# A change to a kernel

A Trainium2 kernel in Tile for eight cores. Each change is traced through the code before it is run; then its result is given, and at the end why.

## The inputs

From the reference program:

~~~python
D_MODEL = 1024
BATCH = 1
SEQ = 1024
DEPTH = 1
HEAD_DIM = 64
N_Q_HEADS = D_MODEL // HEAD_DIM
N_KV_HEADS = 2
GQA_GROUP = N_Q_HEADS // N_KV_HEADS
WINDOW = 128
ATTN_WIDTH = N_Q_HEADS * HEAD_DIM
KV_WIDTH = N_KV_HEADS * HEAD_DIM
N_BUCKETS = 32
MAX_DISTANCE = 128
SGU_WIDTH = D_MODEL
SGU_GROUPS = 8
SGU_GROUP_DIM = SGU_WIDTH // SGU_GROUPS
CHUNK = 128
N_BRANCHES = 2
EPS = 1e-6
NEG_INF = -1e30
SPLITS = (ATTN_WIDTH, KV_WIDTH, KV_WIDTH, ATTN_WIDTH, SGU_WIDTH, SGU_WIDTH, SGU_WIDTH, D_MODEL, D_MODEL)
IN_COLS = 2 * ATTN_WIDTH + 2 * KV_WIDTH + 3 * SGU_WIDTH + N_BRANCHES * D_MODEL
kernel_name = "hybrid_swa_sink_gmlp_gated_block"
_drawn_inputs = setup_float32
def setup_float32(seed: int = 0) -> dict:
    key = jax.random.key(0)
    ks = jax.random.split(key, 16)
    f32 = jnp.float32
    nrm = lambda k, shape, s: jax.random.normal(k, shape, f32) * s
    return {
        "x": nrm(ks[0], (BATCH, SEQ, D_MODEL), 1.0),
        "rel_bias": nrm(ks[1], (N_BUCKETS, N_Q_HEADS), 0.5),
        "pre_norm": 1.0 + nrm(ks[2], (DEPTH, D_MODEL), 0.05),
        "post_norm": 1.0 + nrm(ks[3], (DEPTH, D_MODEL), 0.05),
        "w_in": nrm(ks[4], (DEPTH, D_MODEL, IN_COLS), D_MODEL ** -0.5),
        "sinks": nrm(ks[5], (DEPTH, N_Q_HEADS), 0.5),
        "sgu_ln_g": 1.0 + nrm(ks[6], (DEPTH, SGU_WIDTH), 0.05),
        "sgu_ln_b": nrm(ks[7], (DEPTH, SGU_WIDTH), 0.02),
        "w_spatial": nrm(ks[8], (DEPTH, SGU_GROUPS, CHUNK, CHUNK), CHUNK ** -0.5),
        "b_spatial": 1.0 + nrm(ks[9], (DEPTH, SGU_GROUPS, CHUNK), 0.1),
        "w_branch_a": nrm(ks[10], (DEPTH, ATTN_WIDTH, D_MODEL), ATTN_WIDTH ** -0.5),
        "w_branch_b": nrm(ks[11], (DEPTH, SGU_WIDTH, D_MODEL), SGU_WIDTH ** -0.5),
        "w_out": nrm(ks[12], (DEPTH, D_MODEL, D_MODEL), D_MODEL ** -0.5),
    }
def setup_float32(seed=0):
    import zlib
    import numpy as np
    out = dict(_drawn_inputs(seed))
    spreads = {}
    factors = {'sinks': 8.0, 'sgu_ln_g': 2.929, 'sgu_ln_b': 7.314}
    for name, (base, spread) in spreads.items():
        noise = np.random.default_rng([zlib.crc32(name.encode()), seed]).standard_normal(out[name].shape)
        drawn = base * np.exp(spread * noise) if base else spread * noise
        out[name] = __import__('jax').numpy.asarray(drawn.astype(out[name].dtype))
    for name, factor in factors.items():
        out[name] = (out[name] * factor).astype(out[name].dtype)
    return out
def setup_inputs():
    return {k: jnp.asarray(v).astype(jnp.bfloat16) for k, v in setup_float32(0).items()}
~~~

## The kernel

This version passes the check below.

~~~python
import numpy as np
import ml_dtypes
import concourse.bass as bass
from concourse import mybir
from concourse.libnrt import (
    PhysicalAddress,
    get_dma_mask_from_physical,
    logical_to_physical_core_id,
)
BF = mybir.dt.bfloat16
F32 = mybir.dt.float32
ACT = mybir.ActivationFunctionType
ALU = mybir.AluOpType
EPS = 1e-6
NEG = -1e30
WINDOW = 128
N_BUCKETS = 32
MAX_DISTANCE = 128
ROWS = ("core_a", "core_b")
OFF_Q, OFF_K, OFF_V, OFF_GA, OFF_U, OFF_VB, OFF_GB, OFF_MA, OFF_MB = (
    0, 1024, 1152, 1280, 2304, 3328, 4352, 5376, 6400)
def input_shard_spec():
    return {
        "x": (None, ROWS, None),
        "rel_bias": (None, "hbm"),
        "sinks": (None, "hbm"),
        "sgu_ln_g": (None, "hbm"),
        "sgu_ln_b": (None, "hbm"),
        "w_spatial": (None, "hbm", None, None),
        "b_spatial": (None, "hbm", None),
        "w_branch_a": (None, None, "hbm"),
        "w_branch_b": (None, None, "hbm"),
    }
def _peer(arm, rank):
    base = arm.logical - arm.logical % 8
    phys = logical_to_physical_core_id(base + rank, arm.node_id_4)
    pa = PhysicalAddress.from_phys(phys, arm.node_id_4)
    return pa, get_dma_mask_from_physical(arm.pa.phys, phys)
def _mask_between(arm, src, dst):
    base = arm.logical - arm.logical % 8
    s = logical_to_physical_core_id(base + src, arm.node_id_4)
    d = logical_to_physical_core_id(base + dst, arm.node_id_4)
    return get_dma_mask_from_physical(s, d)
def _bucket(dist):
    max_exact = N_BUCKETS // 2
    large = max_exact + (np.log(np.maximum(dist, max_exact) / max_exact)
                         / np.log(MAX_DISTANCE / max_exact)
                         * (N_BUCKETS - max_exact)).astype(np.int32)
    large = np.minimum(large, N_BUCKETS - 1)
    return np.where(dist < max_exact, dist, large).astype(np.int32)
def _constants():
    bf = ml_dtypes.bfloat16
    t = np.arange(384)
    dist = 255 - t
    ok = (dist >= 0) & (dist < WINDOW)
    buck = _bucket(np.clip(dist, 0, None))
    onehot = np.zeros((33, 384), np.float32)
    onehot[buck[ok], t[ok]] = 1.0
    onehot[32, ~ok] = 1.0
    flags = np.zeros((8, 128), np.float32)
    flags[0:2] = NEG
    return onehot.astype(bf), flags
def kernel(tc, ins, outs):
    nc = tc.nc
    POOL, SP = mybir.EngineType.Pool, mybir.EngineType.SP
    PE, V, S, G = nc.tensor, nc.vector, nc.scalar, nc.gpsimd
    x, w_in, out = ins["x"], ins["w_in"], outs[0]
    onehot_np, flags_np = _constants()
    onehot_d = nc.inline_tensor(onehot_np, name="c_onehot")
    flags_d = nc.inline_tensor(flags_np, name="c_flags")
    scr = nc.dram_tensor("bias_scr", [8, 384], BF)
    pace_d = nc.dram_tensor("pace_scr", [16, 8], BF)
    pace_f = nc.dram_tensor("pace_scr_f", [16, 8], F32)
    tags = {"w_vb": "wA", "w_o": "wA", "w_q": "wB", "w_ba": "wB", "w_u": "wC", "w_mb": "wC"}
    with (
        tc.sbuf_pool(name="sb", bufs=1) as sb,
        tc.sbuf_pool(name="wk", bufs=2) as wk,
        tc.psum_pool(name="ps", bufs=8) as pp,
        tc.manual_schedule(),
    ):
        x_sb = sb.tile([128, 2, 1024], BF, name="x_sb")
        ident = sb.tile([128, 128], BF, name="ident")
        gTr = sb.tile([8, 128], BF, name="gTr")
        rel = sb.tile([128, 8], BF, name="rel")
        onehot = sb.tile([128, 384], BF, name="onehot")
        warm = sb.tile([128, 256], BF, name="warm")
        V.memset(warm[:], 0.0)
        V.memset(rel[:], 0.0)
        V.memset(rel[32:33, :], NEG)
        V.memset(onehot[:], 0.0)
        nc.sync.dma_start(out=x_sb[:, 0, 0:512], in_=x[0, 0:128, 0:512])
        nc.scalar.dma_start(out=x_sb[:, 0, 512:1024], in_=x[0, 0:128, 512:1024])
        nc.gpsimd.dma_start(out=gTr[:], in_=ins["pre_norm"][0, :].rearrange("(k p) -> k p", p=128))
        nc.scalar.dma_start(out=x_sb[:, 1, :], in_=x[0, 128:256, :])
        flip = sb.tile([128, 128], BF, name="flip")
        causal = sb.tile([128, 128], BF, name="causal")
        ones = sb.tile([128, 128], BF, name="ones")
        G.memset(ones[:], 1.0)
        G.affine_select(out=ident[:], in_=ones[:], pattern=[[1, 128]], base=0, channel_multiplier=-1,
                        compare_op=ALU.is_equal, fill=0.0)
        nc.gpsimd.dma_start(out=rel[0:32, :], in_=ins["rel_bias"][:, :])
        nc.gpsimd.dma_start(out=onehot[0:33, :], in_=onehot_d[:, :])
        G.affine_select(out=flip[:], in_=ones[:], pattern=[[1, 128]], base=-127, channel_multiplier=1,
                        compare_op=ALU.is_equal, fill=0.0)
        G.affine_select(out=causal[:], in_=ones[:], pattern=[[1, 128]], base=0, channel_multiplier=-1,
                        compare_op=ALU.is_ge, fill=0.0)
        pid = nc.sync.partition_id()
        half = nc.sync.snap(pid % 2)
        c512 = nc.sync.snap(half * 512)
        r512 = nc.sync.snap(512 - half * 512)
        w_src = w_in[0].rearrange("(k p) c -> p k c", p=128)
        def w_tile(name, width=512):
            return sb.tile([128, 8, width], BF, name=name, tag=tags.get(name, name))
        def load_k(t, off, chunks):
            n = 8 // chunks
            for i in range(chunks):
                nc.sync.dma_start(out=t[:, i * n:(i + 1) * n, :],
                                  in_=w_src[:, i * n:(i + 1) * n, bass.ds(half * 512 + off, 512)])
        def load_c(t, off, width=512, chunks=2, parts=None):
            n = width // chunks
            for i in parts or range(chunks):
                nc.sync.dma_start(out=t[:, :, i * n:(i + 1) * n],
                                  in_=w_src[:, :, bass.ds(half * width + off + i * n, n)])
        def load_rows(t, src):
            for j, off in ((0, c512), (1, r512)):
                nc.sync.dma_start(out=t[:, 4 * j:4 * j + 4, :],
                                  in_=src[0, bass.ds(off, 512), :].rearrange("(k p) c -> p k c", p=128))
        def load(name, shape, src, dtype=BF):
            t = sb.tile(shape, dtype, name=name)
            nc.sync.dma_start(out=t[:], in_=src)
            return t
        w_vb = w_tile("w_vb")
        load_k(w_vb, OFF_VB, 4)
        paces = []
        def pace(src):
            i = len(paces)
            paces.append(src)
            nc.sync.dma_start(out=(pace_f if src.dtype == F32 else pace_d)[i:i + 1, 0:src.shape[-1]], in_=src)
        w_ga, w_ma, w_bb = (w_tile(n) for n in ("w_ga", "w_ma", "w_bb"))
        brev = sb.tile([128, 8, 256], BF, name="brev")
        postg = sb.tile([128, 512], BF, name="postg")
        xr = sb.tile([128, 512], BF, name="xr")
        pgq = sb.tile([128, 256], BF, name="pgq")
        epst = sb.tile([128, 1], F32, name="epst")
        G.memset(epst[:], EPS)
        xr2 = sb.tile([128, 2, 256], BF, name="xr2")
        st_own = sb.tile([128, 2, 6], F32, name="st_own")
        st_rem = sb.tile([128, 2, 6], F32, name="st_rem")
        kv_own = sb.tile([128, 2, 192], BF, name="kv_own")
        kv_halo = sb.tile([128, 192], BF, name="kv_halo")
        V.memset(kv_halo[:], 0.0)
        gb_own = sb.tile([128, 4, 256], BF, name="gb_own")
        gb_rem = sb.tile([128, 4, 256], BF, name="gb_rem")
        ga_own = sb.tile([128, 4, 256], BF, name="ga_own")
        ga_rem = sb.tile([128, 4, 256], BF, name="ga_rem")
        blocks = ((0, 128), (128, 64), (192, 64))
        m_own = [sb.tile([128, 4, n] if i == 0 else [128, 2, 4, 32], BF, name=f"m_own{i}") for i, (_, n) in enumerate(blocks)]
        m_rem = [sb.tile([128, 4, n if i == 0 else 32], BF, name=f"m_rem{i}") for i, (_, n) in enumerate(blocks)]
        m_sel = [None] + [sb.tile([128, 4, 32], BF, name=f"m_sel{i}") for i in (1, 2)]
        ss_own = [sb.tile([128, 1], BF if i else F32, name=f"ss_own{i}") for i in range(3)]
        ss_rem = sb.tile([128, 1], F32, name="ss_rem")
        fin = [None] + [sb.tile([128, 256], BF, name=f"fin{i}") for i in (1, 2)]
        allr = [[sb.tile([128, 2, 1024], BF, name=f"allr0{h}") for h in range(2)]]
        for i in (1, 2):
            both = sb.tile([128, 2, 1024], BF, name=f"allr{i}")
            allr.append([both[64 * h:64 * h + 64] for h in range(2)])
        shared = [st_rem, kv_halo, gb_rem, ga_rem, *m_rem, ss_rem, *allr[0], *allr[1], *allr[2]]
        neghalf = sb.tile([128, 2], F32, name="neghalf")
        G.memset(neghalf[:], -0.5)
        scrap = sb.tile([128, 1], F32, name="scrap")
        def rsqrt_pool(dst, src, scale):
            G.tensor_scalar(dst, src, scale, EPS, ALU.mult, ALU.add)
            G.tensor_tensor(dst, dst, neghalf[:, 0:dst.shape[1]], ALU.pow)
        with tc.collective(replica_groups=[list(range(8))], shared_outs=[t[:] for t in shared], sems=10) as cc:
            s_kv, s_p, s_q, s_r, s_o = *cc.sems[0:4], cc.sems[4:10]
            s_st, s_gb, s_ga, s_s = s_p, s_q, s_r, s_q
            s_m = (s_p, s_p, s_r)
            def to_partner(dst, src, sem, first=None):
                for arm in tc.SwitchCoreId([POOL]):
                    if first:
                        first(arm)
                    pa, mask = _peer(arm, (arm.logical % 8) ^ 1)
                    cc.remote_dma(dst, src(1 - arm.logical % 2) if callable(src) else src, remote_sem=sem,
                                  pid=pa.pnc, routing_id=pa.rid, dma_engine_mask=mask)
                cc.wait_inc(sem, 16, acquire=[dst])
            S.activation(scrap[:], warm[:, 0:1], ACT.Gelu)
            wps = pp.tile([128, 512], F32, name="wps", tag="ps")
            for i in range(9):
                PE.matmul(wps[:, 0:256], lhsT=warm[:, 0:128], rhs=warm[:], start=True, stop=True)
            xT = sb.tile([128, 8, 256], BF, name="xT")
            ssq = sb.tile([128, 2], F32, name="ssq")
            rs = sb.tile([128, 2], F32, name="rs")
            diag = sb.tile([128, 2, 128], BF, name="diag")
            gT = sb.tile([128, 8], BF, name="gT")
            ext = sb.tile([8, 384], BF, name="ext")
            def bias_rows():
                eps_ = pp.tile([8, 384], F32, name="eps_", tag="ps")
                PE.matmul(eps_[:], lhsT=rel[:], rhs=onehot[:], start=True, stop=True)
                S.copy(ext[:], eps_[:])
            xps = {}
            for b in range(2):
                sq = wk.tile([128, 1024], BF, name="sq")
                S.activation(sq[:], x_sb[:, b, :], ACT.Square, accum_out=ssq[:, b:b + 1])
                for k4 in range(2):
                    ps = xps[k4, b] = pp.tile([128, 4, 128], BF, name="xps", tag="ps")
                    for k in range(4):
                        kk = 4 * k4 + k
                        PE.transpose(ps[:, k, :], x_sb[:, b, kk * 128:(kk + 1) * 128], ident[:])
                        if b == 0 and kk == 3:
                            gps = pp.tile([128, 8], BF, name="gps", tag="ps")
                            PE.transpose(gps[:], gTr[:], ident[0:8, 0:8])
                            V.tensor_copy(gT[:], gps[:])
            for b in range(2):
                for k4 in range(2):
                    V.tensor_tensor(xT[:, 4 * k4:4 * k4 + 4, b * 128:(b + 1) * 128], xps[k4, b][:],
                                    gT[:, 4 * k4:4 * k4 + 4].unsqueeze(2).to_broadcast([128, 4, 128]), ALU.mult)
            w_u = w_tile("w_u")
            w_kv = w_tile("w_kv", 128)
            w_q = w_tile("w_q")
            w_gb = w_tile("w_gb")
            for k in (0, 4):
                nc.sync.dma_start(out=w_u[:, k:k + 4, 0:256],
                                  in_=w_src[:, k:k + 4, bass.ds(half * 512 + OFF_U, 256)])
            for j, off in ((0, OFF_K), (1, OFF_V)):
                nc.sync.dma_start(out=w_kv[:, :, 64 * j:64 * j + 64], in_=w_src[:, :, bass.ds(half * 64 + off, 64)])
            rsqrt_pool(rs[:], ssq[:], 1.0 / 1024)
            for b in range(2):
                V.tensor_scalar(diag[:, b, :], ident[:], rs[:, b:b + 1], None, ALU.mult)
            rB = sb.tile([128, 256], BF, name="rB")
            hT = sb.tile([128, 8, 256], BF, name="hT")
            vps = [pp.tile([128, 512], F32, name="vps", tag="ps") for _ in range(2)]
            for k in range(0, 8, 2):
                for b in range(2):
                    for kk in (k, k + 1):
                        PE.matmul(vps[b][:], lhsT=xT[:, kk, b * 128:(b + 1) * 128], rhs=w_vb[:, kk, :],
                                  start=kk == 0, stop=kk == 7)
                    if k == 2 and b == 1:
                        bias_rows()
                    if k == 4 and b == 0:
                        rps = pp.tile([128, 256], F32, name="rps", tag="ps")
                        PE.matmul(rps[:], lhsT=ones[:], rhs=diag[:].rearrange("p b f -> p (b f)"),
                                  start=True, stop=True)
                        S.copy(rB[:], rps[:])
                        for k2 in range(0, 8, 2):
                            V.tensor_tensor(hT[:, k2:k2 + 2, :], xT[:, k2:k2 + 2, :],
                                            rB[:].unsqueeze(1).to_broadcast([128, 2, 256]), ALU.mult)
            nc.sync.dma_start(out=scr[:, :], in_=ext[:])
            load_c(w_q, OFF_Q, parts=(0,))
            for k in (0, 4):
                nc.sync.dma_start(out=w_u[:, k:k + 4, 256:512],
                                  in_=w_src[:, k:k + 4, bass.ds(half * 512 + OFF_U + 256, 256)])
            nc.sync.dma_start(out=brev[:], in_=bass.AP(scr, 0, [[1, 128], [384, 8], [1, 256]]))
            sinks = load("sinks", [128, 8], ins["sinks"][0, :].partition_broadcast(128))
            flag = load("flag", [128, 1], flags_d[bass.ds(pid, 1), :].rearrange("a p -> p a"), F32)
            vg = sb.tile([128, 2, 512], BF, name="vg")
            for b in range(2):
                S.activation(vg[:, b, :], vps[b][:], ACT.Gelu, scale=rs[:, b:b + 1])
                V.bn_stats(st_own[:, b, :], vg[:, b, :])
            def proj_pair(w, i, between=None):
                ps = pp.tile([128, 2, 256], F32, name="prj", tag="ps")
                for j in range(2):
                    c = 2 * i + j
                    for k in range(8):
                        PE.matmul(ps[:, j, :], lhsT=w[:, k, c * 128:(c + 1) * 128], rhs=hT[:, k, :],
                                  start=k == 0, stop=k == 7)
                    if j == 0 and between:
                        between()
                return ps
            to_partner(st_rem[:], st_own[:], s_st)
            def load_q1(k):
                nc.sync.dma_start(out=w_q[:, k:k + 4, 256:512],
                                  in_=w_src[:, k:k + 4, bass.ds(half * 512 + OFF_Q + 256, 256)])
            uT = sb.tile([128, 4, 256], BF, name="uT")
            def proj_u(i):
                ps = proj_pair(w_u, i)
                S.activation(uT[:, 2 * i:2 * i + 2, :], ps[:], ACT.Gelu)
            proj_u(0)
            kps = pp.tile([128, 256], F32, name="kps", tag="ps")
            for k in range(8):
                PE.matmul(kps[:], lhsT=w_kv[:, k, :], rhs=hT[:, k, :], start=k == 0, stop=k == 7)
            kvT = sb.tile([128, 2, 128], BF, name="kvT")
            S.copy(kvT[:], kps[:].rearrange("p (b f) -> p b f", b=2))
            for j in range(2):
                V.tensor_copy(kv_own[64 * j:64 * j + 64, :, 0:128], kps[0:64, :].rearrange("p (b f) -> p b f", b=2))
            vvps = pp.tile([128, 2, 128], BF, name="vvps", tag="ps")
            def turn_v():
                for b in range(2):
                    PE.transpose(vvps[:, b, :], kvT[:, b, :], ident[:])
                V.tensor_copy(kv_own[:, :, 128:192], vvps[:, :, 64:128])
            ps = proj_pair(w_q, 0, turn_v)
            load_q1(0)
            pace(kv_own[0:1, 1, 128:136])
            load_q1(4)
            lng = load("lng", [128, 512], ins["sgu_ln_g"][0, :].partition_broadcast(128))
            lnb = load("lnb", [128, 512], ins["sgu_ln_b"][0, :].partition_broadcast(128))
            load_c(w_ga, OFF_GA, parts=(0,))
            load_c(w_ga, OFF_GA, parts=(1,))
            for arm in tc.SwitchCoreId([POOL]):
                me = arm.logical % 8
                if me < 6:
                    pa, mask = _peer(arm, me + 2)
                    cc.remote_dma(kv_halo[:], kv_own[:, 1, :], remote_sem=s_kv, pid=pa.pnc, routing_id=pa.rid,
                                  dma_engine_mask=mask)
                if me >= 2:
                    cc.wait_inc(s_kv, bin(_mask_between(arm, me - 2, me)).count("1"), acquire=[kv_halo[:]])
            qT = sb.tile([128, 4, 256], BF, name="qT")
            S.activation(qT[:, 0:2, ::-1], ps[:], ACT.Copy, scale=0.125)
            wsp = load("wsp", [128, 4, 128], ins["w_spatial"][0].rearrange("g t s -> t g s"))
            bsrow = sb.tile([128, 2, 128], BF, name="bsrow")
            G.memset(bsrow[:], 0.0)
            for i in range(2):
                nc.sync.dma_start(out=bsrow[64 * i:64 * i + 1],
                                  in_=ins["b_spatial"][0, 2 * i:2 * i + 2, :].unsqueeze(0))
            load_c(w_gb, OFF_GB, parts=(0,))
            sinkf = sb.tile([128, 8], F32, name="sinkf")
            V.tensor_copy(sinkf[:], sinks[:])
            bias0 = sb.tile([128, 8, 256], BF, name="bias0")
            S.activation(bias0[:, :, 0:128], brev[:, :, 0:128], ACT.Identity, bias=flag[:])
            proj_u(1)
            S.activation(scrap[:], ones[:, 0:1], ACT.Exp)
            load_c(w_gb, OFF_GB, parts=(1,))
            mv = sb.tile([128, 2, 2], F32, name="mv")
            st = sb.tile([128, 2, 12], F32, name="st")
            V.tensor_copy(st[:, :, 0:6], st_own[:])
            V.tensor_copy(st[:, :, 6:12], st_rem[:])
            for b in range(2):
                V.bn_aggr(mv[:, b, :], st[:, b, :])
            lrs = sb.tile([128, 2], F32, name="lrs")
            rsqrt_pool(lrs[:], mv[:, :, 1], 1.0)
            vn = sb.tile([128, 2, 512], BF, name="vn")
            vc = sb.tile([128, 2, 512], BF, name="vc")
            G.tensor_copy(bias0[:, :, 128:256], brev[:, :, 128:256])
            for b in range(2):
                V.tensor_scalar(vc[:, b, :], vg[:, b, :], mv[:, b, 0:1], lrs[:, b:b + 1], ALU.subtract, ALU.mult)
            G.tensor_tensor(vc[:], vc[:], lng[:].unsqueeze(1).to_broadcast([128, 2, 512]), ALU.mult)
            G.tensor_tensor(vn[:], vc[:], lnb[:].unsqueeze(1).to_broadcast([128, 2, 512]), ALU.add)
            ug = sb.tile([128, 4, 256], BF, name="ug")
            sga = sb.tile([128, 4, 256], BF, name="sga")
            def gate_pe(w, i):
                ps = proj_pair(w, i)
                th = wk.tile([128, 2, 256], F32, name="th")
                return ps, th
            def gate_act(pair):
                S.activation(pair[1][:], pair[0][:], ACT.Tanh, scale=0.5)
            def gate_dve(pair, dst):
                V.scalar_tensor_tensor(dst, pair[1][:], 1.0, pair[0][:], ALU.add, ALU.mult)
            def gate_b_dve(pair, i):
                gt = wk.tile([128, 2, 256], BF, name="gt")
                gate_dve(pair, gt[:])
                V.tensor_tensor(ug[:, 2 * i:2 * i + 2, :], uT[:, 2 * i:2 * i + 2, :], gt[:], ALU.mult)
            scs = {}
            mx = sb.tile([128, 8, 2], F32, name="mx")
            nm = sb.tile([128, 8, 2], F32, name="nm")
            dn = sb.tile([128, 8, 2], F32, name="dn")
            es = sb.tile([128, 8, 2], F32, name="es")
            rr = sb.tile([128, 8, 2], F32, name="rr")
            probs = {}
            def scores(hp):
                pss = [pp.tile([128, 2, 256], F32, name="pss", tag="ps") for _ in range(2)]
                for n in (1, 0):
                    for kb in range(2):
                        for e in range(2):
                            lo = e * 64
                            if n == 0 and kb == 0:
                                rhs = kv_halo[lo:lo + 64, 0:128]
                            else:
                                rhs = kv_own[lo:lo + 64, n - 1 + kb, 0:128]
                            PE.matmul(pss[e][:, n, kb * 128:(kb + 1) * 128],
                                      lhsT=qT[lo:lo + 64, hp, (1 - n) * 128:(2 - n) * 128], rhs=rhs,
                                      start=True, stop=True)
                sc = scs[hp] = wk.tile([128, 2, 2, 256], F32, name="sc", bufs=3)
                return sc, pss
            def row_max(hp, sc, pss):
                hs = slice(2 * hp, 2 * hp + 2)
                for n in (1, 0):
                    for e in range(2):
                        h = 2 * hp + e
                        V.tensor_tensor_reduce(sc[:, e, n, :], pss[e][:, n, :], (bias0, brev)[n][:, h, :], 1.0,
                                               sinkf[:, h:h + 1], ALU.add, ALU.max, mx[:, h, n:n + 1])
                V.tensor_scalar(nm[:, hs, :], mx[:, hs, :], -1.0, None, ALU.mult)
                V.tensor_tensor(es[:, hs, :], nm[:, hs, :],
                                sinkf[:, hs].unsqueeze(2).to_broadcast([128, 2, 2]), ALU.add)
            def exps(hp):
                hs = slice(2 * hp, 2 * hp + 2)
                pr = probs[hp] = wk.tile([128, 4, 256], BF, name="pr")
                S.activation(es[:, hs, :], es[:, hs, :], ACT.Exp)
                for e in range(2):
                    h = 2 * hp + e
                    for n in range(2):
                        S.activation(pr[:, 2 * e + n, :], scs[hp][:, e, n, :], ACT.Exp,
                                     bias=nm[:, h, n:n + 1], accum_out=dn[:, h, n:n + 1])
            def normalise(hp):
                hs = slice(2 * hp, 2 * hp + 2)
                pr = probs[hp]
                pn = wk.tile([128, 4, 256], BF, name="pn")
                V.tensor_tensor(dn[:, hs, :], dn[:, hs, :], es[:, hs, :], ALU.add)
                V.reciprocal(rr[:, hs, :], dn[:, hs, :])
                for e in range(2):
                    for n in range(2):
                        V.tensor_scalar(pn[:, 2 * e + n, :], pr[:, 2 * e + n, :],
                                        rr[:, 2 * hp + e, n:n + 1], None, ALU.mult)
                probs[hp] = pn
            def transpose_p(hp):
                pT = wk.tile([128, 2, 2, 2, 2, 64], BF, name="pT")
                tps = [pp.tile([128, 2, 2, 2, 64], F32, name="tps", tag="ps") for _ in range(2)]
                for e in range(2):
                    for n in range(2):
                        for kb in range(2):
                            for j in range(2):
                                rows = slice(64 - 64 * j, 128 - 64 * j)
                                PE.matmul(tps[j][:, e, n, kb, :],
                                          lhsT=probs[hp][rows, 2 * e + n, kb * 128:(kb + 1) * 128],
                                          rhs=flip[rows, 64 * j:64 * j + 64], start=True, stop=True)
                for j in range(2):
                    S.copy(pT[:, j], tps[j][:])
                probs[hp] = pT
            def attend(hp):
                pT = probs[hp]
                ops_ = pp.tile([128, 256], F32, name="ops_", tag="ps")
                for n in range(2):
                    for kb in range(2):
                        vsrc = kv_halo[:, 128:192] if (n == 0 and kb == 0) else kv_own[:, n - 1 + kb, 128:192]
                        for e in range(2):
                            PE.matmul(ops_[e * 64:(e + 1) * 64, n * 128:(n + 1) * 128], lhsT=vsrc,
                                      rhs=pT[:, :, e, n, kb, :], start=kb == 0, stop=kb == 1)
                return lambda: V.tensor_tensor(ga_own[:, hp, :], ops_[:], sga[:, hp, :], ALU.mult)
            tA = sb.tile([128, 2, 4, 128], F32, name="tA")
            tB = sb.tile([128, 2, 4, 128], F32, name="tB")
            def merge_gate(w, t, b, between=None):
                ps = pp.tile([128, 4, 128], F32, name="mps", tag="ps")
                for c in range(4):
                    for k in range(8):
                        PE.matmul(ps[:, c, :], lhsT=w[:, k, c * 128:(c + 1) * 128],
                                  rhs=hT[:, k, b * 128:(b + 1) * 128], start=k == 0, stop=k == 7)
                    if c == 1 and between:
                        between()
                S.activation(t[:, b], ps[:], ACT.Tanh, scale=0.5)
            def half_sum(ps, w, src, r0, n, j, slots=(0, 1, 2, 3)):
                for c in range(4):
                    for k in range(4):
                        PE.matmul(ps[:, slots[c], :], lhsT=w[:, 4 * j + k, c * 128:(c + 1) * 128],
                                  rhs=src[:, k, r0:r0 + n], start=j == 0 and c == 0 and k == 0,
                                  stop=j == 1 and c == 3 and k == 3)
            def branch(w, own, rem, r0, n):
                ps = pp.tile([128, 4, n], F32, name="yps", tag="ps")
                half_sum(ps, w, own, r0, n, 0)
                half_sum(ps, w, rem, r0, n, 1)
                return ps
            def branch_b(i):
                r0, n = blocks[i]
                ls = slice(r0 % 128, r0 % 128 + n)
                ps = branch(w_bb, gb_own, gb_rem, r0, n)
                mb = wk.tile([128, 4, n], BF, name="mb", tag="mb")
                V.scalar_tensor_tensor(mb[:], tB[:, r0 // 128, :, ls], 1.0, ps[:], ALU.add, ALU.mult)
                return mb
            def branch_a(i, mb, first=None):
                r0, n = blocks[i]
                ls = slice(r0 % 128, r0 % 128 + n)
                ps = branch(w_ba, ga_own, ga_rem, r0, n)
                ma = wk.tile([128, 4, n], BF, name="ma", tag="ma")
                V.scalar_tensor_tensor(ma[:], tA[:, r0 // 128, :, ls], 1.0, ps[:], ALU.add, ALU.mult)
                if i == 0:
                    V.tensor_tensor(m_own[i][:], ma[:], mb[:], ALU.add)
                    to_partner(m_rem[i][:], m_own[i][:], s_m[i])
                else:
                    V.tensor_tensor(m_own[i][:], *(t[:].rearrange("p k (c r) -> p c k r", c=2) for t in (ma, mb)),
                                    ALU.add)
                    to_partner(m_rem[i][:], lambda c: m_own[i][:, c], s_m[i], first)
                    V.tensor_copy(m_sel[i][:].unsqueeze(1), m_own[i][:, bass.ds(half_v, 1)])
            ops = {}
            def square_sum(i, ps, width):
                sq = wk.tile([128, width], BF, name="osq", tag="osq")
                S.activation(sq[:], ps[:], ACT.Square, scale=0.25 / 32, accum_out=ss_own[i][:])
                to_partner(ss_rem[:], ss_own[i][:], s_s)
            def out_wide():
                ps = ops[0] = pp.tile([128, 512], F32, name="outps", tag="ps")
                for k in range(8):
                    src = m_own[0] if k < 4 else m_rem[0]
                    PE.matmul(ps[:], lhsT=src[:, k % 4, :], rhs=w_o[:, k, 0:512], start=k == 0, stop=k == 7)
                square_sum(0, ps, 512)
            def out_part(i, j):
                if j == 0:
                    ops[i] = pp.tile([128, 256], F32, name="outq", tag="ps")
                src = (m_sel, m_rem)[j][i]
                for k in range(4):
                    for q in range(4):
                        PE.matmul(ops[i][32 * q:32 * q + 32, :], lhsT=src[:, k, :],
                                  rhs=w_o[:, 4 * j + k, 256 * q:256 * q + 256],
                                  start=j == 0 and k == 0, stop=j == 1 and k == 3)
            def squares(i):
                sq = wk.tile([128, 256], BF, name="sq")
                with nc.allow_low_precision(reason="four bf16 partial sums, added in f32"):
                    S.activation(sq[:], ops[i][:], ACT.Square, scale=0.25 / 32, accum_out=ss_own[i][:])
            def total(i):
                tot = pp.tile([128, 1], F32, name="tot", tag="ps")
                PE.matmul(tot[:], lhsT=sel, rhs=ss_own[i][:], start=True, stop=True)
                return tot
            def finish_half(i, tot):
                og = wk.tile([128, 256], F32, name="ogq")
                V.scalar_tensor_tensor(og[:], ops[i][:], 0.25, pgq[:], ALU.mult, ALU.mult)
                sd = wk.tile([128, 1], F32, name="sd")
                S.activation(sd[:], tot[:], ACT.Sqrt, bias=epst[:])
                ors = wk.tile([128, 1], F32, name="ors")
                V.reciprocal(ors[:], sd[:])
                V.scalar_tensor_tensor(fin[i][:], og[:], ors[:], xr2[:, i - 1, :], ALU.mult, ALU.add)
            def finish_wide():
                og = wk.tile([128, 512], F32, name="og")
                V.scalar_tensor_tensor(og[:], ops[0][:], 0.25, postg[:], ALU.mult, ALU.mult)
                ors = wk.tile([128, 1], F32, name="ors0")
                se = wk.tile([128, 1], F32, name="se")
                G.tensor_scalar(se[:], ss_own[0][:], EPS, None, ALU.add)
                G.tensor_tensor(ors[:], se[:], ss_rem[:], ALU.add)
                G.tensor_tensor(ors[:], ors[:], neghalf[:, 0:1], ALU.pow)
                V.scalar_tensor_tensor(allr[0][0][:, 0, 0:512], og[:], ors[:], xr[:], ALU.mult, ALU.add)
            def send_wide(arm):
                me = arm.logical % 8
                if me:
                    pa, mask = _peer(arm, 0)
                    r, c = me >> 1, me & 1
                    cc.remote_dma(allr[0][r // 2][:, r % 2, c * 512:(c + 1) * 512], allr[0][0][:, 0, 0:512],
                                  remote_sem=s_o[r // 2],
                                  pid=pa.pnc, routing_id=pa.rid, dma_engine_mask=mask)
            def write_wide(r2):
                for arm in tc.SwitchCoreId([POOL, SP]):
                    if arm.logical % 8 == 0:
                        n = sum(bin(_mask_between(arm, s, 0)).count("1")
                                for s in range(max(1, 4 * r2), 4 * r2 + 4))
                        cc.wait_inc(s_o[r2], n, acquire=[allr[0][r2][:]])
                        nc.sync.dma_start(
                            out=out[0].rearrange("(r b p) f -> b p r f", b=2, p=128)[0, :, 2 * r2:2 * r2 + 2, :],
                            in_=allr[0][r2][:])
            def gather_halves():
                for arm in tc.SwitchCoreId([POOL]):
                    me = arm.logical % 8
                    if me == 0:
                        place_half(1, G)
                    else:
                        pa, mask = _peer(arm, 0)
                        for i in (1, 2):
                            for q in range(4):
                                col = 256 * (q ^ (2 * (me % 2)))
                                cc.remote_dma(allr[i][me // 4][32 * (me % 2):32 * (me % 2) + 32, me // 2 % 2, col:col + 256],
                                              fin[i][32 * q:32 * q + 32, :], remote_sem=s_o[2 * i + me // 4],
                                              pid=pa.pnc, routing_id=pa.rid, dma_engine_mask=mask)
            def place_half(i, engine):
                for q in range(4):
                    engine.tensor_copy(allr[i][0][0:32, 0, 256 * q:256 * q + 256], fin[i][32 * q:32 * q + 32, :])
            def write_half(i):
                for arm in tc.SwitchCoreId([POOL, SP]):
                    if arm.logical % 8 == 0:
                        dst = out[0].rearrange("(r b p) f -> b p r f", b=4, p=64)[i + 1]
                        for r2 in range(2):
                            n = sum(4 * bin(_mask_between(arm, s, 0)).count("1")
                                    for s in range(max(1, 4 * r2), 4 * r2 + 4))
                            cc.wait_inc(s_o[2 * i + r2], n, acquire=[allr[i][r2][:]])
                            nc.sync.dma_start(out=dst[:, 2 * r2:2 * r2 + 2], in_=allr[i][r2][:])
            def mix(after):
                mps = [pp.tile([128, 2, 2, 128], F32, name="mixps", tag="ps") for _ in range(2)]
                for i, ps in enumerate(mps):
                    rows = slice(64 * i, 64 * i + 64)
                    PE.matmul(ps[:], lhsT=ones[rows, :],
                              rhs=bsrow[rows].unsqueeze(2).to_broadcast([64, 2, 2, 128]), start=True, stop=False)
                for i, ps in enumerate(mps):
                    for j in range(2):
                        g = 2 * i + j
                        for n in range(2):
                            PE.matmul(ps[:, j, n, :], lhsT=vn[:, n, g * 128:(g + 1) * 128], rhs=wmT[:, g, :],
                                      start=False, stop=j == 1 and n == 1)
                for i, ps in enumerate(mps):
                    V.tensor_tensor(gb_own[:, 2 * i:2 * i + 2, :], ps[:].rearrange("p j n t -> p j (n t)"),
                                    ug[:, 2 * i:2 * i + 2, :], ALU.mult)
                after()
                to_partner(gb_rem[:], gb_own[:], s_gb)
            w_ba = w_tile("w_ba")
            w_mb = w_tile("w_mb")
            w_o = sb.tile([128, 8, 1024], BF, name="w_o")
            s0 = scores(0)
            s1 = scores(1)
            row_max(0, *s0)
            exps(0)
            row_max(1, *s1)
            psq = proj_pair(w_q, 1)
            ga0 = gate_pe(w_ga, 0)
            gate_act(ga0)
            load_c(w_mb, OFF_MB)
            exps(1)
            V.tensor_scalar(qT[:, 2:4, ::-1], psq[:], 0.125, None, ALU.mult)
            normalise(0)
            gate_dve(ga0, sga[:, 0:2, :])
            ga1 = gate_pe(w_ga, 1)
            gate_act(ga1)
            load_c(w_ma, OFF_MA)
            load_rows(w_bb, ins["w_branch_b"])
            s2 = scores(2)
            normalise(1)
            gate_dve(ga1, sga[:, 2:4, :])
            row_max(2, *s2)
            transpose_p(0)
            gb0 = gate_pe(w_gb, 0)
            gate_act(gb0)
            transpose_p(1)
            s3 = scores(3)
            wps2 = pp.tile([128, 4, 128], BF, name="wps2", tag="ps")
            for g in range(4):
                PE.transpose(wps2[:, g, :], wsp[:, g, :], ident[:])
            wmT = sb.tile([128, 4, 128], BF, name="wmT")
            V.tensor_tensor(wmT[:], wps2[:], causal[:].unsqueeze(1).to_broadcast([128, 4, 128]), ALU.mult)
            exps(2)
            row_max(3, *s3)
            normalise(2)
            gate_b_dve(gb0, 0)
            gb1 = gate_pe(w_gb, 1)
            load_rows(w_ba, ins["w_branch_a"])
            gate_act(gb1)
            exps(3)
            merge_gate(w_mb, tB, 0)
            attend(0)()
            gate1 = attend(1)
            normalise(3)
            gate_b_dve(gb1, 1)
            transpose_p(2)
            mix(gate1)
            merge_gate(w_ma, tA, 0, lambda: transpose_p(3))
            attend(2)()
            attend(3)()
            to_partner(ga_rem[:], ga_own[:], s_ga)
            pace(ga_own[0:1, 3, 0:8])
            for j, off in ((0, c512), (1, r512)):
                nc.sync.dma_start(out=w_o[:, 4 * j:4 * j + 4, 0:512], in_=ins["w_out"][
                    0, bass.ds(off, 512), bass.ds(c512, 512)].rearrange("(k p) c -> p k c", p=128))
            nc.sync.dma_start(out=postg[:], in_=ins["post_norm"][0, bass.ds(c512, 512)].partition_broadcast(128))
            nc.sync.dma_start(out=xr[:], in_=x[0, 0:128, bass.ds(c512, 512)])
            mb0 = branch_b(0)
            branch_a(0, mb0)
            pace(m_own[0][0:1, 0, 0:8])
            for j, off in ((0, c512), (1, r512)):
                nc.sync.dma_start(out=w_o[:, 4 * j:4 * j + 4, 512:1024], in_=ins["w_out"][
                    0, bass.ds(off, 512), bass.ds(r512, 512)].rearrange("(k p) c -> p k c", p=128))
            for q in range(4):
                col = (c512, r512)[q // 2] + 256 * (q % 2)
                nc.sync.dma_start(out=pgq[32 * q:32 * q + 32, :],
                                  in_=ins["post_norm"][0, bass.ds(col, 256)].partition_broadcast(32))
                nc.sync.dma_start(out=xr2[32 * q:32 * q + 32, :, :], in_=x[0, 128:256, bass.ds(col, 256)].rearrange(
                    "(i r) f -> r i f", i=2)[bass.ds(half * 32, 32)])
            merge_gate(w_mb, tB, 1)
            out_wide()
            pid_v = V.partition_id()
            half_v = V.snap(pid_v % 2)
            merge_gate(w_ma, tA, 1)
            sel = sb.tile([128, 4, 32], BF, name="sel")
            sel_f = sb.tile([128, 32], F32, name="sel_f")
            V.tensor_reduce(out=sel_f[:], in_=ident[:].rearrange("p (a j) -> p j a", a=4), op=ALU.add,
                            axis=mybir.AxisListType.X)
            V.tensor_copy(sel[:], sel_f[:].unsqueeze(1).to_broadcast([128, 4, 32]))
            sel = sel[:].rearrange("p a j -> p (a j)")
            S.activation(scrap[:], ones[:, 0:1], ACT.Sqrt)
            finish_wide()
            branch_a(1, branch_b(1), send_wide)
            branch_a(2, branch_b(2))
            pace(m_own[2][0:1, 0, 0, 0:8])
            write_wide(0)
            out_part(1, 0)
            out_part(1, 1)
            squares(1)
            write_wide(1)
            out_part(2, 0)
            t1 = total(1)
            finish_half(1, t1)
            out_part(2, 1)
            squares(2)
            t2 = total(2)
            finish_half(2, t2)
            gather_halves()
            place_half(2, V)
            write_half(1)
            write_half(2)
~~~

## The check

Each version is built for the chip and then run in the instruction-level simulator with its race detector on. The run must end, and the outputs must be finite and agree with the reference within bounds. A version can fail by a data race, a semaphore race, a deadlock, NaN or inf, wrong values, a read of memory that it has not written, or a refusal by the build. The simulator fills memory that was never written with NaN and refuses most reads of bytes that still belong to an earlier tile. Tile gives a tile its slot at its first write; tiles of one tag take their slots in the order in which the code first writes them, while other ready work may be reordered; a deadlock over slots is found when the kernel is built.

## Change 1, to the kernel above

~~~diff
--- before.py
+++ after.py
@@ -540,20 +540,22 @@
                             for q in range(4):
                                 col = 256 * (q ^ (2 * (me % 2)))
                                 cc.remote_dma(allr[i][me // 4][32 * (me % 2):32 * (me % 2) + 32, me // 2 % 2, col:col + 256],
-                                              fin[i][32 * q:32 * q + 32, :], remote_sem=s_o[2 * i + me // 4],
+                                              fin[i][32 * q:32 * q + 32, :], remote_sem=s_q if i == 1 and me == 1 else s_o[2 * i + me // 4],
                                               pid=pa.pnc, routing_id=pa.rid, dma_engine_mask=mask)
             def place_half(i, engine):
                 for q in range(4):
                     engine.tensor_copy(allr[i][0][0:32, 0, 256 * q:256 * q + 256], fin[i][32 * q:32 * q + 32, :])
-            def write_half(i):
+            def write_halves():
                 for arm in tc.SwitchCoreId([POOL, SP]):
                     if arm.logical % 8 == 0:
-                        dst = out[0].rearrange("(r b p) f -> b p r f", b=4, p=64)[i + 1]
-                        for r2 in range(2):
+                        for i, r0, r1, sem in ((1, 0, 1, s_q), (1, 1, 2, s_o[2]), (1, 2, 4, s_o[3]),
+                                               (2, 0, 2, s_o[4]), (2, 2, 4, s_o[5])):
                             n = sum(4 * bin(_mask_between(arm, s, 0)).count("1")
-                                    for s in range(max(1, 4 * r2), 4 * r2 + 4))
-                            cc.wait_inc(s_o[2 * i + r2], n, acquire=[allr[i][r2][:]])
-                            nc.sync.dma_start(out=dst[:, 2 * r2:2 * r2 + 2], in_=allr[i][r2][:])
+                                    for s in range(max(1, 2 * r0), 2 * r1))
+                            src = allr[i][r0 // 2][:, r0 % 2:r0 % 2 + r1 - r0]
+                            cc.wait_inc(sem, n, acquire=[src])
+                            dst = out[0].rearrange("(r b p) f -> b p r f", b=4, p=64)[i + 1]
+                            nc.sync.dma_start(out=dst[:, r0:r1], in_=src)
             def mix(after):
                 mps = [pp.tile([128, 2, 2, 128], F32, name="mixps", tag="ps") for _ in range(2)]
                 for i, ps in enumerate(mps):
@@ -672,5 +674,4 @@
             finish_half(2, t2)
             gather_halves()
             place_half(2, V)
-            write_half(1)
-            write_half(2)
+            write_halves()
~~~

### Trace

1. Diff, hunk by hunk.
   - `gather_halves`: the `remote_sem` of core 1's four block-1 sends changes from `s_o[2]` to `s_q`. Data, source and destination are unchanged.
   - `write_half(i)` becomes `write_halves()`: five wait-and-store pairs in one switch instead of four in two. It touches `s_q`, `s_o[2..5]`, `allr[1]`, `allr[2]` and `out`.
   - Tail: one call replaces `write_half(1)` and `write_half(2)`. No pool tag, PSUM bank or tile changes.

2. Semaphore map. `s_kv, s_p, s_q, s_r, s_o = *cc.sems[0:4], cc.sems[4:10]` gives `s_o` six entries, indices 0 to 5. The new tuples use `s_o[2]` to `s_o[5]`, all in range. `s_st, s_gb, s_ga, s_s = s_p, s_q, s_r, s_q` means `s_q` already carries two messages: `gb_rem` in `mix` and `ss_rem` in `square_sum`. `square_sum` is called only from `out_wide`, so there are two earlier waits of 16 on each core. On core 0, both earlier increments come from core 1, its partner (`^ 1`).

3. Counts on core 0, tuple by tuple, from `range(max(1, 2 * r0), 2 * r1)`.
   - (1,0,1,s_q): senders {1}. Core 1 sends four pieces (q = 0..3) for i = 1 with `s_q`. The wait is 4 times the bit count of the 1-to-0 mask, the same mask `_peer(arm, 0)` returns on core 1.
   - (1,1,2,s_o[2]): senders {2,3}. For i = 1, me = 2 or 3, `2 * i + me // 4` is 2. Core 1 no longer reaches it, and the count no longer includes it.
   - (1,2,4,s_o[3]): senders {4..7}; me // 4 = 1 gives index 3.
   - (2,0,2,s_o[4]): senders {1,2,3}. Core 1 with i = 2 fails `i == 1 and me == 1` and uses index 4.
   - (2,2,4,s_o[5]): senders {4..7}, index 5.
   Every increment sent to core 0 has exactly one wait that counts it, so no wait starves.

4. Bytes covered by each wait. The destination is `allr[i][me // 4][32 * (me % 2):..., me // 2 % 2, col:col + 256]`. Core 1: half 0, partitions 32:64, slot 0. Cores 2 and 3: half 0, slot 1, partitions 0:32 and 32:64. The `s_q` tuple's `src` is `allr[1][0][:, 0:1]`: slot 0, whose partitions 0:32 are written by `place_half(1, G)` on core 0 and 32:64 by core 1. For core 1 the columns are 256*(q^2) = 512, 768, 0, 256: all 1024 columns. The next `src` is `allr[1][0][:, 1:2]`, filled by cores 2 and 3. The third is `allr[1][1][:, 0:2]`, cores 4 to 7. Each store reads only what its own wait, or a core 0 copy, covers; nothing unwritten is read.

5. Shapes. `dst` is `[64, 4, 1024]` after indexing `[i + 1]`. `dst[:, 0:1]`, `dst[:, 1:2]` and `dst[:, 2:4]` match sources `[64,1,1024]`, `[64,1,1024]` and `[64,2,1024]`. `r0 // 2` and `r0 % 2` give (0,0), (0,1), (1,0), (0,0), (1,0). Rows r = 0, 1, 2-3 for i = 1 and 0-1, 2-3 for i = 2 cover the block once each. These are SBUF-to-DRAM copies with the partition in dim 0 only, issued from SP.

6. Can core 1's new increments on `s_q` satisfy core 0's earlier wait for `ss_rem`? This is the dangerous place: both come from core 1, and the Trainium skill's DMA page says two DMAs are not ordered by being issued on one queue. If core 1 could send `fin[1]` while core 0 still waits for the sum, the count could be met by the wrong bytes.
   The path to `fin[1]` on core 1: `finish_half(1, t1)` reads `ops[1]`, finished by `out_part(1, 1)`, whose `src` is `m_rem[1]`. Core 1 gets `m_rem[1]` only through its `s_m[1]` wait, fed by core 0's `to_partner(m_rem[1], ...)` in `branch_a(1, ...)`.
   On core 0, `m_own[1]` is written by a VectorE `tensor_tensor` in `branch_a(1)`. Under `tc.manual_schedule()` it stands after `finish_wide()`, whose last VectorE instruction reads `ors`. `ors` comes from `G.tensor_tensor(ors[:], se[:], ss_rem[:], ALU.add)`, which needs the `ss_rem` wait (`acquire=[dst]`).
   The Trainium skill's tensor-engine page describes VectorE as strict FIFO, and an instruction held on a wait holds those behind it. So core 0 passes its `ss_rem` wait, then produces `m_own[1]`, then sends it; only then can core 1 compute and send `fin[1]`. The question closes on `G.tensor_tensor(ors[:], se[:], ss_rem[:], ALU.add)`.

7. Could the `gb` increments be mixed in? `gb_rem` is consumed by core 0 in `branch_b(0)`, before `branch_a(0)` and `out_wide`. By step 6 `fin[1]` leaves later still. At the third wait, 16 + 16 have arrived and been waited for; the remainder can only be the four `fin[1]` messages.

8. Other cores' use of `s_q`. Only core 0 receives the new increments, since the destination is `_peer(arm, 0)`, and only core 0's arm has the third wait. Arms with differing waits already occur for `s_kv`, where only `me >= 2` waits. No later wait on `s_q` follows.

9. Can the stores race with remote writes still arriving? The slot-0 store of `allr[1][0]` may run while cores 2 and 3 write slot 1 of the same tile. Slots are 2048 bytes apart within a partition, with no shared byte. Block 2 lives in another tile. `place_half(1, G)` writes slot 0 before the wait and store in program order. `place_half(2, V)` still precedes the stores, as its call stands before `write_halves()`.

10. Deadlock. Core 0's waits run in the order `s_q`, `s_o[2]`, `s_o[3]`, `s_o[4]`, `s_o[5]`. The senders issue in `gather_halves` and need nothing from core 0 after `m_rem[2]` and earlier, sent before the first of these waits. Serial waits only delay. `write_wide` still uses `s_o[0]` and `s_o[1]`, untouched.

11. Build. `acquire=[src]` is now a slice of a shared tile rather than a whole one. How the collective helper treats a slice is not printed; the byte ranges themselves are right. Every new name (`sem`, `r0`, `r1`, `src`, `dst`) is set before use, with `src` set before the wait and `dst` before the DMA.

12. Weighing. No count, byte range or order is found wrong. The riskiest new access is the third message on `s_q`, closed by the dependence of core 0's `m_own[1]` on its own `ss_rem` read. The residue is the partial acquire. The forecast is a pass.

Verdict before the run: it passes the check (chance of passing: 85 in 100).

### Result

The version passed the check.

## Why change 1 passed

A near version failed with a semaphore race:

~~~text
concourse.bass_interp.WorkerRaceCondition: Worker process crashed during simulation: 1 (exit code 1)
Worker 1 raised bass_rust.SemaphoreRace: PE (I-11717) waits for semaphore $104 collective_3_88 >= 32, which can be met by core 1 (I-5479) (incremented it to 32) and also by core 1 (I-6375) (incremented it to 96): on hardware the wait may pass after either.
~~~

From that version to this one:

~~~diff
--- before.py
+++ after.py
@@ -541,5 +541,5 @@
                                 col = 256 * (q ^ (2 * (me % 2)))
                                 cc.remote_dma(allr[i][me // 4][32 * (me % 2):32 * (me % 2) + 32, me // 2 % 2, col:col + 256],
-                                              fin[i][32 * q:32 * q + 32, :], remote_sem=s_r if i == 1 and me == 1 else s_o[2 * i + me // 4],
+                                              fin[i][32 * q:32 * q + 32, :], remote_sem=s_q if i == 1 and me == 1 else s_o[2 * i + me // 4],
                                               pid=pa.pnc, routing_id=pa.rid, dma_engine_mask=mask)
             def place_half(i, engine):
@@ -549,5 +549,5 @@
                 for arm in tc.SwitchCoreId([POOL, SP]):
                     if arm.logical % 8 == 0:
-                        for i, r0, r1, sem in ((1, 0, 1, s_r), (1, 1, 2, s_o[2]), (1, 2, 4, s_o[3]),
+                        for i, r0, r1, sem in ((1, 0, 1, s_q), (1, 1, 2, s_o[2]), (1, 2, 4, s_o[3]),
                                                (2, 0, 2, s_o[4]), (2, 2, 4, s_o[5])):
                             n = sum(4 * bin(_mask_between(arm, s, 0)).count("1")
~~~

The weak point is the reused semaphore: core 1's four `fin[1]` sends add to a slot that core 0 has already used for two messages of 16.

In this version the slot is `s_q`, which carried `gb_rem` and then `ss_rem`. Core 0 meets the count of 32 at `G.tensor_tensor(ors[:], se[:], ss_rem[:], ALU.add)`. VectorE, strict FIFO by the Trainium skill, next reads `ors` in `finish_wide()` and only later writes `m_own[1]` in `branch_a(1, ...)`. Core 1 needs that tile as `m_rem[1]` in `out_part(1, 1)` before `fin[1]` exists. So the later increments cannot precede the earlier wait.

In the near version the slot is `s_r`, used by `ga_rem` and then by `m_rem[2]` (`s_m = (s_p, s_p, s_r)`). The message fits: PE waits for 32, met at 32 or at 96, which is 32 plus 64 from four sends. On `s_r` the message that brings the count to 32 is `m_rem[2]`, and PE reads that buffer only in `out_part(2, 1)`, so that is the waiting read. Core 1's `fin[1]` needs nothing that core 0 produces after that read, and nothing it needs shows that `m_rem[2]` has landed on core 0, so its increments are ordered neither after the wait nor after the increments that the wait counted.

The deciding rule comes from the message: a wait must not be reachable by a later increment that it did not count and that is ordered neither after the wait nor after the increments that it counted. The ordering itself comes from the code.

On a chip. No chip run of this version is shown, and a pass in the simulator leaves that open.

The trace in hindsight. The forecast was right. Step 6 decided it, by following core 0's `ss_rem` read to `m_own[1]`, to core 1's `m_rem[1]`, to `fin[1]`. Step 11 is loose in "rather than a whole one": `allr[1]` and `allr[2]` were already views of the tile `both`, and only the two one-slot block-1 sources are narrower than what was acquired before. Steps 3 and 7 recount: 16 + 16 + 64 = 96, the total in the near version's message. Step 8 leans partly on likeness to `s_kv`; the settled rule is that a count announced inside an arm binds that arm's dependents, and that the join pads the other arms up to the largest count. Step 8's "No later wait on `s_q` follows" holds for the waits written in the code; the end of the kernel still waits for every announced count, and the padding lets that wait be met on the other cores. Step 11 rested on a helper not printed; the pass settles for the simulator that `acquire=[src]` on a slice builds and orders the stores.

To carry over. When a semaphore is reused for one more remote message, trace from the reader that meets the previous count to the sender's new data, and accept the reuse only if the new increments are ordered after that reader's wait, or after the increments that it counted.
